# A change to a kernel

A Trainium2 kernel in raw Bass. Each change is traced through the code before it is run; then its result is given, and at the end why.

## The inputs

From the reference program:

~~~python
D_MODEL = 1024
BATCH = 1
SEQ = 1024
DEPTH = 1
A_HEADS = 4
A_QK_DIM = 64
A_WIDTH = A_HEADS * 2 * A_QK_DIM
Q_BLOCK = 128
N_BUCKETS = 32
MAX_DISTANCE = 128
B_HEADS = 4
B_HEAD_DIM = 64
B_WIDTH = B_HEADS * B_HEAD_DIM
B_DECAY_LORA = 64
B_AAA_LORA = 64
B_GATE_LORA = 128
B_LNX_EPS = 64e-5
C_GROUPS = 4
C_GROUP_DIM = 64
C_WIDTH = C_GROUPS * C_GROUP_DIM
CHUNK = 128
A_COLS = 3 * A_WIDTH
B_COLS = 3 * B_WIDTH + B_DECAY_LORA + B_AAA_LORA + B_GATE_LORA
C_COLS = 2 * C_WIDTH
IN_COLS = A_COLS + B_COLS + C_COLS
MIX_WIDTH = A_WIDTH + B_WIDTH + C_WIDTH
N_EXPERTS = 64
TOP_K = 8
N_GROUPS = 8
TOPK_GROUPS = 4
EXPERTS_PER_GROUP = N_EXPERTS // N_GROUPS
D_EXPERT = 256
D_SHARED = 256
ROUTED_SCALE = 2.5
EXPERT_BLOCK = 256
RMS_EPS = 1e-6
kernel_name = 'hybrid_diffattn_rwkv7_gmlp_moe_block'
~~~

The reference program's inputs, by name, type and shape:

~~~text
x: float32 [1, 1024, 1024]
c: float32 [1, 1024]
w_ada: float32 [1, 1024, 6144]
b_ada: float32 [1, 6144]
norm_pre_mix: float32 [1, 1024]
norm_post_mix: float32 [1, 1024]
norm_pre_ffn: float32 [1, 1024]
norm_post_ffn: float32 [1, 1024]
w_in: float32 [1, 1024, 3072]
w_out: float32 [1, 1024, 1024]
rel_bias_table: float32 [32, 4]
diff_lambda: float32 [1, 4, 64]
diff_subln: float32 [1, 128]
rwkv_mu: float32 [1, 1024]
rwkv_w0: float32 [1, 256]
rwkv_w2: float32 [1, 64, 256]
rwkv_a0: float32 [1, 256]
rwkv_a2: float32 [1, 64, 256]
rwkv_g2: float32 [1, 128, 256]
rwkv_k_k: float32 [1, 256]
rwkv_k_a: float32 [1, 256]
rwkv_r_k: float32 [1, 4, 64]
rwkv_lnx_g: float32 [1, 256]
rwkv_lnx_b: float32 [1, 256]
gmlp_ln_g: float32 [1, 256]
gmlp_ln_b: float32 [1, 256]
gmlp_w_s: float32 [1, 4, 128, 128]
gmlp_b_s: float32 [1, 4, 128]
router_w: float32 [1, 1024, 64]
router_bias: float32 [1, 64]
exp_w1: float32 [1, 64, 1024, 256]
exp_w3: float32 [1, 64, 1024, 256]
exp_w2: float32 [1, 64, 256, 1024]
shared_w1: float32 [1, 1024, 256]
shared_w3: float32 [1, 1024, 256]
shared_w2: float32 [1, 256, 1024]
~~~

## The kernel

This version passes the check below. Parts that the changes do not touch are left out, as marked.

~~~python
import concourse.bass as bass
from concourse import mybir
from contextlib import ExitStack
import math
import numpy as np
F32 = mybir.dt.float32
F32R = mybir.dt.float32r
ALU = mybir.AluOpType
ACT = mybir.ActivationFunctionType
AX = mybir.AxisListType
P = 128
D = 1024
S = 1024
NT = S // P
# ... lines 15 to 31 left out
class Steps:
    def __init__(self, eng, sem):
        self.eng, self.sem, self.n = eng, sem, 0
# ... lines 35 to 38 left out
    def restart(self):
        self.eng.sem_inc(self.sem, 1)
        self.eng.sem_clear(self.sem)
        self.n = 0
def project(nc, io, dr, keep):
# ... lines 44 to 50 left out
    with ExitStack() as ctx:
        sb = lambda n, s, dt=F32: ctx.enter_context(nc.sbuf_tensor(n, s, dt))
        spent = keep["spent"]
        def sem(n):
            spent.append(ctx.enter_context(nc.semaphore(n)))
            return spent[-1]
        hT = [sb(f"hT_{n}", [P, KC, S], F32R) for n in ("high", "low")]
        hT_at = (nc.sbuf_base + 31) // 32 * 32 - 2 * KC * S * 4
        w_at = hT_at + 2 * KC * S * 4
# ... lines 60 to 72 left out
        bank = [ctx.enter_context(nc.psum_tensor(f"pbank{n}", [P, BANK], F32)) for n in range(8)]
# ... lines 74 to 100 left out
        x_rstd, xn_ready, x_mm, hT_high, hT_low = sem("x_rstd"), [sem(f"xn_ready{b}") for b in range(2)], sem("x_mm"), sem("hT_high_done"), sem("hT_low_done")
# ... lines 102 to 114 left out
        block = ctx.enter_context(nc.Block())
        @block.sync
        def _(sp):
# ... lines 118 to 146 left out
            sp.wait_ge(x_mm, 2 * KC)
# ... lines 148 to 166 left out
            for h in range(AH):
                src = bass.AP(by_dist.tensor, h * P * 3 * P + P - 1, [[3 * P - 1, P], [1, 2 * P]])
# ... lines 169 to 175 left out
        def _(pool):
# ... lines 177 to 189 left out
            pool.wait_ge(x_mm, KC)
# ... lines 191 to 200 left out
        def _(act):
# ... lines 202 to 205 left out
            def split(g, i):
                act.wait_ge(w_in[g % 2][i], g // 2 * 16 + 16)
                act.copy(w_high[g % 2][:, pieces[i], :], w_raw[g % 2][:, pieces[i], :]).then_inc(high_done, 1)
# ... lines 209 to 215 left out
            for i in range(4):
                split(0, i)
# ... lines 218 to 223 left out
            for b in range(2):
                for k in range(KC):
                    if b == 0:
                        act.wait_ge(mod_ready, 1 + k // 4)
                    act.wait_ge(x_mm, b * KC + k + 1)
# ... lines 229 to 239 left out
            def evacuate(u):
# ... lines 241 to 245 left out
                if g == Z:
                    act.copy(z[:, n, :], src[:]).then_inc(proj_read, 1)
                elif g == V:
# ... lines 249 to 254 left out
                    act.copy(keep["v"][:, n, :], src[:]).then_inc(proj_read, 1)
                else:
# ... lines 257 to 263 left out
                    else:
                        act.copy(dst, src[:]).then_inc(proj_read, 1)
            for u in range(6 * UNITS):
                g, n = u // UNITS, u % UNITS
                if n % 2 == 1 and g < 5:
                    if g >= 1 and n == 1:
                        act.wait_ge(proj_mm, g * UNITS)
                    split(g + 1, n // 2)
# ... lines 272 to 282 left out
        def _(dve):
            step = Steps(dve, dve_step)
            tt, ts, stt = dve.tensor_tensor, dve.tensor_scalar, dve.scalar_tensor_tensor
# ... lines 286 to 294 left out
            step.then(ts(e_col[:], e_col[:], 1.0, None, ALU.add))
            step.then(dve.reciprocal(e_col[:], e_col[:]))
            step.then(tt(cond[:], c, e_col[:], ALU.mult))
            def ada_add(part, k, src):
                a = acc[part % 2][:]
                if k == 0:
                    q = ts(a, src, cond[:, 0:1], None, ALU.mult)
# ... lines 302 to 305 left out
            def ada_first_add(n, cs, k):
                a, src = acc[0][:, cs], ada_first[k][:, cs]
                dve.wait_ge(ada_in[n][k], 16)
                if k == 0:
                    q = ts(a, src, cond[:, 0:1], None, ALU.mult)
# ... lines 311 to 331 left out
            for b in range(2):
                for k in range(KC):
                    if b == 0 and k == KC - 1:
                        dve.wait_ge(x_rstd, 2)
                        for t in range(4, NT):
                            ts(x[t], x[t], xs[:, 2, t:t + 1], None, ALU.mult).then_inc(xn_ready[1], 1)
# ... lines 338 to 342 left out
                    else:
                        step.then(ts(zt[:], h_bank(b, k)[:], scale[:, k:k + 1], shift[:, k:k + 1], ALU.mult, ALU.add))
# ... lines 345 to 349 left out
            def gelu_arg(t):
                dve.wait_ge(proj_read, t + 1)
                step.then(tt(zt[:], z[:, t, :], z[:, t, :], ALU.mult))
                step.then(ts(zt[:], zt[:], GELU_3, GELU_1, ALU.mult, ALU.add))
                step.then(tt(zt[:], zt[:], z[:, t, :], ALU.mult))
                ts(zt[:], zt[:], -80.0, None, ALU.max).then_inc(arg_ready, 1)
            def gelu(t):
                v = z[:, t, CW:2 * CW]
                dve.wait_ge(e_ready, t + 1)
                step.then(ts(zt[:], zt[:], 1.0, None, ALU.add))
# ... lines 360 to 362 left out
                step.then(ts(st[:, 1:2], st[:, 0:1], -1.0 / CW, None, ALU.mult))
                ts(v, v, st[:, 1:2], None, ALU.add).then_inc(var_in, 1)
# ... lines 365 to 417 left out
            def bias_of(h):
                dve.wait_ge(bias_mm, h + 1)
                step.then(dve.tensor_copy(st[:, 0:1], ps_s[:, 0:1]))
                ts(bias_rows[:, h, :], ps_s[:, 0:3 * P], st[:, 0:1], None, ALU.subtract).then_inc(bias_rows_ready, 1)
# ... lines 422 to 434 left out
        def _(pe):
# ... lines 436 to 449 left out
            def transpose_x(b, k):
# ... lines 451 to 455 left out
                q.then_inc(x_mm, 1)
# ... lines 457 to 535 left out
def attend(nc, io, dr, keep):
    with ExitStack() as ctx:
        sb = lambda n, s: ctx.enter_context(nc.sbuf_tensor(n, s, F32))
        cleared, keep["spent"] = keep["spent"], []
        spent = keep["spent"]
        def sem(n):
            spent.append(ctx.enter_context(nc.semaphore(n)))
            return spent[-1]
# ... lines 544 to 546 left out
        p = [[sb(f"p{b}{m}", [P, (S, S // 2)[b]]) for m in range(2)] for b in range(2)]
        attn = [sb(f"attn{b}", [P, (S, S // 2)[b]]) for b in range(2)]
# ... lines 549 to 552 left out
        ps_long = ctx.enter_context(nc.psum_tensor("ps_long", [P, 2, S], F32))
        ps_short = ctx.enter_context(nc.psum_tensor("ps_short", [P, 2, S // 2], F32))
        ps_s = (ps_long, ps_short)
        ps_t, ps_o = (ctx.enter_context(nc.psum_tensor(n, [P, BANK], F32)) for n in ("ps_attnT", "ps_o"))
# ... lines 557 to 567 left out
        block = ctx.enter_context(nc.Block())
# ... lines 569 to 586 left out
        def _(act):
# ... lines 588 to 598 left out
            def copy_half(i, x):
# ... lines 600 to 603 left out
                act.copy(aT[i % 2][:, a:z, :], ps_t[:, 0:(z - a) * P].rearrange("p (a n) -> p a n", n=P)).then_inc(t_read, 1)
# ... lines 605 to 624 left out
        def _(dve):
            step = Steps(dve, dve_step)
            tt, ts, stt = dve.tensor_tensor, dve.tensor_scalar, dve.scalar_tensor_tensor
# ... lines 628 to 639 left out
            def lambdas():
# ... lines 641 to 645 left out
                step.then(ts(gain[:], gain[:], 1.0 - LAMBDA_INIT, None, ALU.mult))
                dve.wait_ge(lam_exp, 1)
                step.then(tt(lam[:, 0:1], lam[:, 3:4], lam[:, 2:3], ALU.subtract))
                step.then(ts(lam[:, 0:1], lam[:, 0:1], -LAMBDA_INIT, None, ALU.add))
# ... lines 650 to 712 left out
class Chunk:
    def __init__(self, sb, j):
# ... lines 715 to 725 left out
        self.ys, self.yq, self.yo = f("y", BW), f("y_sq", BW), f("y_out", BW)
# ... lines 727 to 737 left out
def rwkv(nc, io, dr, keep):
    HALF = math.exp(-0.5)
    with ExitStack() as ctx:
        sb = lambda n, s: ctx.enter_context(nc.sbuf_tensor(n, s, F32))
        cleared, keep["spent"] = keep["spent"], []
        spent = keep["spent"]
        def sem(n):
            spent.append(ctx.enter_context(nc.semaphore(n)))
            return spent[-1]
        bank = [ctx.enter_context(nc.psum_tensor(f"bank{n}", [P, BANK], F32)) for n in range(8)]
# ... lines 748 to 763 left out
        y_out = [sem(f"y_out{j}") for j in range(2)]
# ... lines 765 to 772 left out
        ta_mm, taT_ready, U_mm, U_ready, state_mm, state_ready, Y_mm, y_copy, y_var, y_rstd, y_ready = (sem(n) for n in (
            "ta_mm", "taT_ready", "U_mm", "U_ready", "state_mm", "state_ready", "Y_mm", "y_copy", "y_var", "y_rstd", "y_ready"))
# ... lines 775 to 791 left out
        at_mm = lambda c, k, e: (c * 7 + k) * 2 + e + 1
# ... lines 793 to 797 left out
        block = ctx.enter_context(nc.Block())
        @block.sync
        def _(sp):
            sp.wait_ge(keep["rwkv_in"], 16 * 14)
            sp.sem_inc(ready, 1)
            def store(c):
                sp.wait_ge(y_ready, c + 1)
                sp.dma_start(dr["ymix"][c * P:(c + 1) * P, AW:AW + BW], chunk[c % 2].yo[:]).then_inc(y_out[c % 2], 16)
# ... lines 806 to 808 left out
            for t in range(2):
                sp.wait_ge(y_out[t], 16)
# ... lines 811 to 814 left out
            for j in range(2):
                sp.wait_ge(y_out[j], 16 * NT // 2)
        @block.gpsimd
        def _(pool):
# ... lines 819 to 832 left out
            def bonus_value(c):
                w = chunk[c % 2]
                pool.wait_ge(bonus, c + 1)
                if c >= 2:
                    pool.wait_ge(y_ready, c - 1)
# ... lines 838 to 849 left out
        def _(act):
# ... lines 851 to 856 left out
            def copy_pow(c, k, e):
                dst = (pow2, pow4, pow8, None, pow2, pow4)[k]
                act.wait_ge(inv_mm, at_mm(c, k, e))
                if k in (2, 5):
                    q = act.copy(dst[:, e, 0], copies(e)[:, 0:2 * SUB].rearrange("p (h n) -> p h n", h=2))
                else:
                    q = act.copy(dst[:, e], copies(e)[:, 0:4 * SUB].rearrange("p (a h n) -> p a h n", a=2, h=2))
                if k == 4:
                    q = act.copy(rhs_half(chunk[c % 2], e), rhs_sums(e))
                q.then_inc(inv_copy, 1)
            def copy_taT(c):
                act.wait_ge(ta_mm, c + 1)
                act.copy(chunk[c % 2].taT[:], pair(bank[7][:, 2 * P:4 * P])).then_inc(taT_ready, 1)
# ... lines 870 to 882 left out
            def copy_ops(c):
                w = chunk[c % 2]
                act.wait_ge(ops_mm, c + 1)
                act.copy(arT_of[c % 3][:], bank[4][:].rearrange("p (a b n) -> p a b n", a=2, b=2))
                act.copy(w.bkT[:], bank[5][:].rearrange("p (a b n) -> p a b n", a=2, b=2)).then_inc(opsT_ready, 1)
            def copy_y(c):
                act.wait_ge(Y_mm, c + 1)
                if c >= 2:
                    act.wait_ge(y_ready, c - 1)
                act.copy(chunk[c % 2].ys[:], bank[7][:, 0:BW]).then_inc(y_copy, 1)
# ... lines 893 to 900 left out
            def new_state(c, u):
# ... lines 902 to 906 left out
                for e in range(2):
                    q = act.copy(new[half(e), :, e, :], Sx[(i + 1) % 2][half(e)])
# ... lines 909 to 914 left out
            def lr_sigmoid(c):
                act.wait_ge(lr_args, c + 1)
                act.copy(chunk[c % 2].lr[:, 0:64], mixed[c][:, 3 * BW + 64:3 * BW + 128])
                sigmoid(chunk[c % 2].lr[:, 64:256], lr_sig)
            def copy_lrT(c):
                act.wait_ge(lr_mm, c + 1)
                act.copy(chunk[c % 2].lrT[:], bank[6][:, 0:2 * P]).then_inc(lrT_ready, 1)
            def copy_gate(c):
                act.wait_ge(lora_mm, c + 1)
                if c >= 6:
                    act.wait_ge(y_ready, c - 5)
                act.copy(gate[c % 6][:], bank[7][:, 0:BW]).then_inc(g_ready, 1)
            def copy_X(c):
# ... lines 928 to 930 left out
                act.copy(chunk[c % 2].rhs[:, 1, :], bank[7][:, BW:2 * BW]).then_inc(X_ready, 1)
# ... lines 932 to 989 left out
        def _(dve):
            step = Steps(dve, dve_step)
            tt, ts, stt = dve.tensor_tensor, dve.tensor_scalar, dve.scalar_tensor_tensor
# ... lines 993 to 998 left out
            dve.sem_inc(state_ready, 1)
            dve.wait_ge(ready, 1)
            def add(c, k, e):
                w = chunk[c % 2]
                dst, src = (w.inv[:, heads(e), :], sums(e)) if k < 4 else (rhs_half(w, e), rhs_sums(e))
                dve.wait_ge(inv_mm, at_mm(c, k, e))
                tt(dst, dst, src, ALU.add).then_inc(inv_add, 1)
            def lr_arguments(c):
# ... lines 1007 to 1009 left out
                ts(w.lr[:, 64:128], p[:, 3 * BW:3 * BW + 64], 2.0, -80.0, ALU.mult, ALU.max)
                ts(w.lr[:, 128:256], p[:, 3 * BW + 128:], -80.0, None, ALU.max).then_inc(lr_args, 1)
# ... lines 1012 to 1015 left out
            def wa_argument(c):
# ... lines 1017 to 1019 left out
                ts(w.wa[:], w.wa[:], -80.0, None, ALU.max).then_inc(wa_ready, 1)
# ... lines 1021 to 1025 left out
            def kk_sum(c):
# ... lines 1027 to 1029 left out
                ts(s[:, 0, :], s[:, 0, :], 1e-24, None, ALU.max).then_inc(kk_ss, 1)
# ... lines 1031 to 1100 left out
            def y_final(c):
# ... lines 1102 to 1106 left out
                if c >= 2:
                    dve.wait_ge(y_out[c % 2], c // 2 * 16)
                tt(w.yo[:], w.ys[:], w.vb[:], ALU.add).then_inc(y_ready, 1)
# ... lines 1110 to 1365 left out
                    state(c - 1, 1)
                    Y(c - 1)
                if here(c + 2):
                    transpose_lr(c + 2)
                if here(c + 1):
                    grams(c + 1)
                if here(c + 2):
                    lora(c + 2)
                if here(c):
                    inverse(c, 5, 1)
                    inverse(c, 6, 0)
                if here(c + 1):
                    A(c + 1)
                    X(c + 1)
                if here(c):
                    inverse(c, 6, 1)
E, F, TOP_K, NG, TOPK_GROUPS = 64, 256, 8, 8, 4
EG = E // NG
# ... lines 1384 to 1390 stand in the diff
W_OUT_AT, RWKV_AT, BIAS_AT = 191 * 1024, 171 * 1024, 202 * 1024
SLOTS_AT = 20640
XG_AT = [118944, 118944 + 4352, 165536, 165536 + 4352]
LISTS = S // P
DROP = -3.0e38
class RouteLane:
    def __init__(self, sb, bank, j):
        f = lambda n, *s: sb(f"{n}{j}", [P, *s])
        self.t0, self.t1, self.p0, self.p1 = bank[4 * j:4 * j + 4]
        self.ym, self.x, self.x2, self.h2, self.ysh = (f(n, D) for n in ("ymix_tile", "x_in", "x2_tile", "h2_tile", "y_shared"))
        self.yT = None if j == 0 else f("ymixT", KC, P)
        self.h2T = f("h2T", KC, P)
        self.sq = f("squares", D) if j == 0 else None
        self.h2T_high = None if j == 0 else sb("h2T_high1", [P, KC, P], F32R)
        self.st = f("norm_stats", 8)
        self.sc, self.bi, self.cand, self.left, self.sel, self.rw = (f(n, E) for n in (
            "scores", "biased", "candidates", "left", "selected", "route_w"))
# ... lines 1408 to 1410 left out
        self.dest = sb(f"list_dest{j}", [P, TOP_K], mybir.dt.int32)
        self.sg, self.acts, self.aT = f("sh_sig", F), f("sh_act", F), f("sh_actT", FC, P)
def norm_route_experts(nc, io, dr, keep, out):
    with ExitStack() as ctx:
        ends = {}
        def sb(n, s, dt=F32):
            made = ctx.enter_context(nc.sbuf_tensor(n, s, dt))
            ends[n] = nc.sbuf_base
            return made
        sem = lambda n: ctx.enter_context(nc.semaphore(n))
        cleared = keep["spent"]
        banks = ctx.enter_context(nc.psum_tensor("rbank", [P, 8, BANK], F32))
        bank = [banks[:, n, :] for n in range(8)]
        ident, upper, w_out, seen, tab, lists = (keep[n] for n in ("ident", "upper", "w_out", "seen", "tab", "list_ids"))
# ... lines 1425 to 1431 left out
        ones, strict, before = sb("ones", [P, P]), sb("strict", [P, P]), sb("group_before", [P, NG, NG])
# ... lines 1433 to 1447 left out
        thr, iota_b, slot_step, iota_c, empty = sb("thresholds", [E, 8]), sb("iota_b", [P, NB]), sb("slot_step", [E, P]), sb("iota_c", [P, 1]), sb("empty_row", [P, 1])
        cnt, more, nblk, end, ind, nbc = sb("counts", [E, 1]), sb("more", [E, 8]), sb("n_blocks", [E, 1]), sb("end", [E, 1]), sb("ended", [E, NB]), sb("nbc", [E, P])
        row_f, row, list_rows = sb("list_row_f", [P, 1]), sb("list_row", [P, 1], mybir.dt.int32), sb("list_rows", [P, P])
        ps_a, ps_b, ps_c = lane[0].t0, lane[0].t1, lane[1].t0
# ... lines 1452 to 1455 left out
        ym_in, acc_out, idx, idx_ready = keep["ym_in"], keep["acc_out"], keep["idx"], keep["idx_ready"]
        yT_high, yT_low, wo_high, wo_low, ws_high, ws_low, h2T_cast, h2T_low = (sem(n) for n in (
            "r_yT_high", "r_yT_low", "r_wo_high", "r_wo_low", "r_ws_high", "r_ws_low", "r_h2T_high", "r_h2T_low"))
        half_mm, yT_mm, proj_mm, up_mm, hT_mm, pos_mm, route_mm, aT_mm, down_mm = (sem(n) for n in (
# ... lines 1460 to 1464 left out
        sched_mm, sched_sums, sched_ends, row_ready, rows_in, rows_T, tab_done = (sem(n) for n in (
            "s_mm", "s_sums", "s_ends", "s_row_ready", "s_rows_in", "s_rows_T", "s_tab"))
        wt_done, first_in = sem("r_weights"), sem("s_first_in")
        first = sb("first_list", [P, 1])
        w13_in, xg_in = keep["w13_in"], keep["xg_in"]
        keep["x2_out"], keep["tab_done"], keep["rbank"] = x2_out, tab_done, banks
        stage = experts(nc, io, dr, keep, out, ctx)
# ... lines 1472 to 1478 left out
        PIECES = [(which, slice(half * KC // 2, (half + 1) * KC // 2)) for which in range(2) for half in range(2)]
        block = ctx.enter_context(nc.Block())
        @block.sync
        def _(sp):
# ... lines 1483 to 1500 left out
            sp.dma_start(dr["h2"][S:S + P, 0:D], lane[0].ysh[:]).then_inc(zero_out, 16)
            sp.dma_start(dr["h2"][S:S + P, D:], lane[0].ysh[:, 0:E]).then_inc(zero_out, 16)
            sp.dma_start(dr["acc"][S:S + P, :], lane[0].ysh[:]).then_inc(zero_out, 16)
            sp.dma_start(dr["lists"], io["c_lists"]).then_inc(lists_in, 16)
            for r in range(-1, NT + 2):
# ... lines 1506 to 1509 left out
                if r == NT:
                    for j in range(2):
                        sp.wait_ge(lists_out[j], nth(NT) * TOP_K)
                    sp.dma_start(first[:], dr["lists"][0:1, :].rearrange("r p -> p r")).then_inc(first_in, 16)
# ... lines 1514 to 1538 left out
        def _(pool):
# ... lines 1540 to 1544 left out
            for t in range(NT):
                w = lane[t % 2]
                pool.wait_ge(pos_done, t + 1)
                for n in range(TOP_K):
                    pool.indirect_dma_start(flat, bass.IndirectOffsetOnAxis(ap=w.dest[:, n:n + 1], axis=0), ids[:, t:t + 1], None).then_inc(lists_out[t % 2], 16)
# ... lines 1550 to 1554 left out
            pool.indirect_dma_start(list_rows[:], None, dr["lists"], bass.IndirectOffsetOnAxis(ap=row[:], axis=0)).then_inc(rows_in, 16)
# ... lines 1556 to 1561 left out
            for n in range(4):
                pool.wait_ge(idx_ready, n + 1)
                pool.indirect_dma_start(keep["xg"][n][:], None, dr["h2"], bass.IndirectOffsetOnAxis(ap=idx[n][:, 1:2], axis=0),
                                         bounds_check=S - 1, oob_is_err=False).then_inc(xg_in[n], 16)
            stage["gpsimd"](pool)
        @block.scalar
        def _(act):
# ... lines 1569 to 1571 left out
            def y_cast(t):
                w, high = lane[t % 2], y_parts(t)[0]
                act.wait_ge(yT_mm, t + 1)
                act.copy(high[:, 0:4, :], k4(w.t0[:]))
                act.copy(high[:, 4:8, :], k4(w.t1[:])).then_inc(yT_high, 1)
# ... lines 1577 to 1593 left out
            def h_copy(t):
                w = lane[t % 2]
                act.wait_ge(hT_mm, t + 1)
                if t >= 2:
                    act.wait_ge(up_mm, t - 1)
                act.copy(w.h2T[:, 0:4, :], k4(w.t0[:]))
                act.copy(w.h2T[:, 4:8, :], k4(w.t1[:])).then_inc(h2T_done, 1)
            def h_cast(t):
                act.wait_ge(h2T_done, t + 1)
                act.copy(h2T_s[t % 2][0][:], lane[t % 2].h2T[:]).then_inc(h2T_cast, 1)
# ... lines 1604 to 1613 left out
            def shared_out(t):
# ... lines 1615 to 1619 left out
                for n, src in enumerate((w.p0, w.p1)):
                    act.wait_ge(down_mm, 2 * t + n + 1)
                    act.copy(w.ysh[:, n * BANK:(n + 1) * BANK], src[:]).then_inc(ysh_done, 1)
            def split_first():
                act.wait_ge(w13_in[0], 64)
                for which, k in PIECES:
                    act.copy(stage["w13_s"][0][0][:, which, k], stage["w13"][:, 0, which, k]).then_inc(stage["w_high"], 1)
            y_cast(0)
            for k in range(KC):
                act.copy(w_out_s[0][:, k, :], w_out[:, k, :]).then_inc(wo_high, 1)
            y_cast(1)
            for r in range(-1, NT - 2):
# ... lines 1632 to 1645 left out
                if r == 0:
                    act.wait_ge(weights_in, 16 * 4)
                    for which, k in PIECES:
                        act.copy(ws13_s[0][:, which, k], ws13[:, which, k]).then_inc(ws_high, 1)
# ... lines 1650 to 1672 left out
        def _(dve):
            step = Steps(dve, dve_step)
            tt, ts, stt = dve.tensor_tensor, dve.tensor_scalar, dve.scalar_tensor_tensor
# ... lines 1676 to 1713 left out
            def shared_arg(t):
                w = lane[t % 2]
                dve.wait_ge(up_mm, t + 1)
                ts(w.sg[:], w.p1[:, 0:F], -80.0, None, ALU.max).then_inc(arg_done, 1)
# ... lines 1718 to 1730 left out
            def logits(t):
                w = lane[t % 2]
                dve.wait_ge(route_mm, t + 1)
                ts(w.sc[:], w.t1[:, 0:E], -80.0, None, ALU.max).then_inc(logit_done, 1)
            def score_groups(t):
                w = lane[t % 2]
                dve.wait_ge(exp_done, t + 1)
                step.then(ts(w.sc[:], w.sc[:], 1.0, None, ALU.add))
# ... lines 1739 to 1744 left out
            def choose(t):
# ... lines 1746 to 1752 left out
                step.then(ts(w.gr[:], w.gr[:], TOPK_GROUPS - 0.5, None, ALU.is_lt))
                step.then(ts(w.gs[:], w.gr[:], -NEG, NEG, ALU.mult, ALU.add))
# ... lines 1755 to 1760 left out
                ts(w.sel[:], w.left[:], DROP, None, ALU.is_equal).then_inc(sel_done, 1)
            def weigh(t):
# ... lines 1763 to 1766 left out
                step.then(ts(w.ws[:, 1:2], w.ws[:, 0:1], 1e-20, None, ALU.add))
# ... lines 1768 to 1770 left out
                ts(w.wt[:], w.rw[:], w.ws[:, 2:3], ROUTED_SCALE, ALU.mult, ALU.mult).then_inc(wt_done, 1)
            def places(t):
# ... lines 1773 to 1778 left out
                step.then(dve.max(w.top[:], w.left[:]))
                step.then(tt(seen[:], seen[:], w.sel[:], ALU.add))
                ts(w.dest[:], w.top[:], -1.0, None, ALU.add).then_inc(pos_done, 1)
            def block_counts():
                dve.wait_ge(sched_mm, 1)
                step.then(dve.tensor_copy(cnt[:], ps_a[0:E, 0:1]))
                step.then(ts(more[:], thr[:], cnt[:], None, ALU.is_lt))
                step.then(dve.tensor_reduce(nblk[:], more[:], AX.X, ALU.add))
                dve.tensor_copy(nbc[:], nblk[:].to_broadcast([E, P])).then_inc(sched_sums, 1)
            def block_ends():
                dve.wait_ge(sched_mm, 2)
                step.then(dve.tensor_copy(end[:], ps_b[0:E, 0:1]))
                ts(ind[:], iota_b[0:E, :], end[:], None, ALU.is_ge).then_inc(sched_ends, 1)
            def block_rows():
                dve.wait_ge(sched_mm, 3)
                step.then(stt(row_f[:], ps_b[:, 2 * E:2 * E + 1], float(LISTS), iota_c[:], ALU.mult, ALU.add))
                step.then(tt(row_f[:], row_f[:], ps_b[:, 2 * E + 1:2 * E + 2], ALU.subtract))
                ts(row[:], row_f[:], float(E * LISTS), None, ALU.min).then_inc(row_ready, 1)
# ... lines 1797 to 1804 stand in the diff
                step.then(dve.tensor_copy(lists[:, 0:P], ps_c[:, 0:P]))
                for j in range(1, 4):
                    dve.tensor_copy(idx[j][:, 1:2], lists[:, j:j + 1]).then_inc(idx_ready, 1)
            def first_row():
                dve.wait_ge(first_in, 16)
                dve.tensor_copy(idx[0][:, 1:2], first[:]).then_inc(idx_ready, 1)
            def split_first(pieces):
                for n in pieces:
                    which, k = PIECES[n]
                    dve.wait_ge(stage["w_high"], n + 1)
                    tt(stage["w13_s"][0][1][:, which, k], stage["w13"][:, 0, which, k], stage["w13_s"][0][0][:, which, k],
                       ALU.subtract).then_inc(stage["w_low"], 1)
            y_rest(0)
            for k in range(KC):
                dve.wait_ge(wo_high, k + 1)
                tt(w_out_s[1][:, k, :], w_out[:, k, :], w_out_s[0][:, k, :], ALU.subtract).then_inc(wo_low, 1)
            y_rest(1)
            for r in range(-1, NT - 2):
# ... lines 1823 to 1842 left out
                if r == 0:
                    for n, (which, k) in enumerate(PIECES):
                        dve.wait_ge(ws_high, n + 1)
                        tt(ws13_s[1][:, which, k], ws13[:, which, k], ws13_s[0][:, which, k], ALU.subtract).then_inc(ws_low, 1)
# ... lines 1847 to 1893 left out
        def _(pe):
# ... lines 1895 to 1938 left out
            def up(t, steps):
# ... lines 1940 to 1952 left out
                if steps[-1] == KC - 1:
                    q.then_inc(up_mm, 1)
# ... lines 1955 to 2028 left out
            mm(ps_b[0:E, 0:1], upper[0:E, 0:E], nblk[:], start=True, stop=True).then_inc(sched_mm, 1)
            up(NT - 1, range(4, KC))
            pe.wait_ge(sched_ends, 1)
            mm(ps_b[:, E:2 * E], nbc[:], upper[0:E, 0:E], start=True, stop=True)
            mm(ps_a[:, 0:NB], ones[0:E, :], ind[:], start=True, stop=True)
            mm(ps_b[:, 2 * E:2 * E + 1], ind[:, 0:P], ones[0:E, 0:1], start=True, stop=True)
            mm(ps_b[:, 2 * E + 1:2 * E + 2], ind[:, 0:P], nblk[:], start=True, stop=True)
            mm(ps_a[:, NB:2 * NB], slot_step[:], ind[:], start=True, stop=True).then_inc(sched_mm, 1)
# ... lines 2037 to 2043 left out
def experts(nc, io, dr, keep, out, ctx):
    DE = D + E
    sem = lambda n: ctx.enter_context(nc.semaphore(n))
    ident, tab, lists, tab_done, x2_out = keep["ident"], keep["tab"], keep["list_ids"], keep["tab_done"], keep["x2_out"]
# ... lines 2048 to 2052 left out
    idx, xg, acc_out = keep["idx"], keep["xg"], keep["acc_out"]
# ... lines 2054 to 2059 left out
    small = xg23 + 2 * row + 5 * D * 4
    w13_at = W_OUT_AT - P * 4
    xT = [at("xT_high", [P, KC, P], y1_at + D * 4, F32R), at("xT_low", [P, KC, P], small - D * 4, F32R)]
    w13_s = [[at(f"w13_{n}0", [P, 2, KC, F], w13_at + j * 4 * D * 4, F32R) for j, n in enumerate(("high", "low"))],
             [at("w13_high1", [P, 2, KC, F], half1, F32R), at("w13_low1", [P, 2, KC, F], xg23 + 2 * row, F32R)]]
    y = [at("y_rows0", [P, D], half1 + 4 * D * 4), at("y_rows1", [P, D], y1_at)]
    assert half1 + 5 * D * 4 <= xg23
    aT_s = [at("actT_high", [P, FC, P], w13_at + 8 * D * 4, F32R), keep["actT_low"]]
    wslot = [at(f"slot_w{j}", [P, 1], small + j * 32) for j in range(4)]
    assert small + 4 * 32 <= w13_at and w13_at + 8 * D * 4 + FC * P * 4 < 224 * 1024
    banks = keep["rbank"]
    k8 = lambda x: x.rearrange("p b (k n) -> p (b k) n", k=KC // 2)
    ps_x, ps_y, ps_h = banks[:, 0:2, :], banks[:, 2:4, :], banks[:, 4, :]
    ps_a = banks[:, 5, 0:FC * P].rearrange("p (k n) -> p k n", k=FC)
    list_turns = lists[:, 0:NB // 4 * 4].rearrange("p (n c) -> p c n", c=4)
    held = sem("held")
    w13_in, w2_in = keep["w13_in"], keep["w2_in"]
    w13_ready, w2_ready = sem("w13_ready"), sem("w2_ready")
# ... lines 2078 to 2086 stand in the diff
    acc_post = [nc.alloc_sbuf_tensor_at(f"acc_post{t}", [P, D], F32, offset=W_OUT_AT + t * D * 4) for t in range(NT)]
    squares = [nc.alloc_sbuf_tensor_at(f"acc_squares{n}", [P, D], F32, offset=half1 + n * D * 4) for n in range(2)]
# ... lines 2089 to 2095 stand in the diff
        return eng.value_load(tab[0:1, bass.ds(n, 1)], min_val=0, max_val=E - 1)
    def slot_of(eng, n):
        return eng.value_load(tab[0:1, bass.ds(n + NB, 1)], min_val=0, max_val=SLOTS - 1)
    def sync(sp):
        def load(e, s, turn, after):
            if after is not None:
                sp.wait_ge(w_low, sp.value_load(tab[0:1, bass.ds(after + ENDS4, 1)], min_val=4, max_val=4 * BLOCKS))
            if after is not None or s >= PREFETCHED:
                load_up(sp, io, keep, e, s)
            if after is not None or s:
                before = (s - 1) % SLOTS
                sp.wait_ge(w2_in[before], turn * 32 + (32 if s else 0))
                sp.sem_inc(w2_ready, 1)
            if after is not None:
                sp.wait_ge(d_low, sp.value_load(tab[0:1, bass.ds(after + ENDS, 1)], min_val=1, max_val=BLOCKS))
            if after is not None or s >= PREFETCHED:
                load_down(sp, io, keep, e, s)
            sp.wait_ge(w13_in[s], turn * 64 + 64)
            sp.sem_inc(w13_ready, 1)
        for s in range(SLOTS):
            load(s, s, 0, None)
        sp.wait_ge(tab_done, 1)
        with sp.Fori(1, E // SLOTS) as i:
            for s in range(SLOTS):
                load(i * SLOTS + s, s, i, i * SLOTS + s - SLOTS)
        sp.wait_ge(w2_in[SLOTS - 1], E // SLOTS * 32)
        sp.sem_inc(w2_ready, 1)
        for half in range(2):
            sp.wait_ge(w_low, sp.value_load(tab[0:1, ENDS4 + E - SLOTS + 1 + half:ENDS4 + E - SLOTS + 2 + half], min_val=4, max_val=4 * BLOCKS))
            for t in range(4 * half, 4 * half + 4):
# ... lines 2126 to 2132 stand in the diff
            sp.wait_ge(sums, t + 1)
            sp.dma_start(out[0][t * P:(t + 1) * P, :], x2[t]).then_inc(outs, 16)
        sp.wait_ge(outs, 16 * NT)
# ... lines 2136 to 2179 stand in the diff
        def silu(n):
            act.wait_ge(up_mm, n + 1)
            act.activation(sg[:], ps_h[:, 0:F], ACT.Silu).then_inc(silu_done, 1)
        def y_copy(n, j):
# ... lines 2184 to 2208 stand in the diff
        act.wait_ge(w_low, (nb + 3) // 4 * 16 + 8)
        for t in range(NT):
            act.wait_ge(acc_in[t], 16)
            f_after.then(act.activation(squares[t % 2][:], acc_tile[t][:], ACT.Square, accum_out=f_st[:, t, 0:1]))
            f_after.then(act.activation(f_st[:, t, 1:2], f_st[:, t, 0:1], ACT.Ln, scale=1.0 / D, bias=keep["eps"][:, 0:1]))
            act.activation(f_st[:, t, 2:3], f_st[:, t, 1:2], ACT.Exp, scale=-0.5).then_inc(f_rstd, 1)
    def vector(dve):
# ... lines 2216 to 2225 stand in the diff
                                  ALU.subtract).then_inc(w_low, 2)
# ... lines 2227 to 2234 stand in the diff
            dve.wait_ge(x_copied, n + 1)
            dve.tensor_tensor(xT[1][:], k8(ps_x), xT[0][:], ALU.subtract).then_inc(x_low, 1)
        def activate(n, j):
# ... lines 2238 to 2256 stand in the diff
        dve.wait_ge(keep["post_in"], 16)
        def times_post(t):
            dve.wait_ge(acc_in[t], 16)
            dve.tensor_tensor(acc_post[t][:], acc_tile[t][:], post[:], ALU.mult).then_inc(posted, 1)
        times_post(0)
        for t in range(NT):
            if t + 1 < NT:
                times_post(t + 1)
            dve.wait_ge(keep["x2_in"][t // 4], 64)
            dve.wait_ge(posted, t + 1)
            dve.wait_ge(f_rstd, t + 1)
            dve.scalar_tensor_tensor(x2[t], acc_post[t][:], f_st[:, t, 2:3], x2[t], ALU.mult, ALU.add).then_inc(sums, 1)
    def tensor(pe):
        pe.wait_ge(tab_done, 1)
        nb = n_blocks(pe)
        pe.sem_inc(dn_mm, 1)
        def x_transpose(n, j, turn):
            pe.wait_ge(xg_in[j], turn * 16 + 16)
            for k in range(KC):
                q = pe.transpose(ps_x[:, k // 4, (k % 4) * P:(k % 4 + 1) * P], xg[j][:, 0:D].rearrange("p (c k) -> p k c", k=KC)[:, k, :], ident[:])
            q.then_inc(x_mm, 1)
        def up(n, par):
            pe.wait_ge(x_copied, n + 1)
            pe.wait_ge(w_high, n * 4 + 4)
            up_pass(n, par, 0, 0)
            pe.wait_ge(w_low, n * 4 + 4)
            up_pass(n, par, 0, 1)
            pe.wait_ge(x_low, n + 1)
            up_pass(n, par, 1, 0).then_inc(up_mm, 1)
        def up_pass(n, par, a, z):
            for k in range(KC):
                q = pe.matmul(ps_h.rearrange("p (a n) -> p a n", a=2), xT[a][:, k, :], w13_s[par][z][:, :, k, :],
                              start=(k + a + z == 0), stop=(k == KC - 1 and a == 1))
            return q
        def down(n):
            pe.wait_ge(y_ready, n + 1)
            pe.wait_ge(d_high, n + 1)
            down_pass(0, 0)
            pe.wait_ge(aT_ready, n + 1)
            down_pass(1, 0)
            pe.wait_ge(d_low, n + 1)
            down_pass(0, 1).then_inc(dn_mm, 1)
# ... lines 2299 to 2305 left out
        pe.wait_ge(idx_ready, 4)
        up(0, 0)
        x_transpose(1, 1, 0)
        with pe.Fori(0, TURNS) as i:
            with pe.If(nb > i * 4):
                for j in range(4):
                    b = i * 4 + j
                    pe.wait_ge(act_ready, b + 1)
                    for k in range(FC):
                        q = pe.transpose(ps_a[:, k, :], sg[:].rearrange("p (c k) -> p k c", k=FC)[:, k, :], ident[:])
                    q.then_inc(at_mm, 1)
# ... lines 2317 to 2321 left out
def load_up(eng, io, keep, e, s):
    w13 = keep["w_experts"][:, s, 0:2 * KC * F].rearrange("p (a k f) -> p a k f", a=2, k=KC)
    for which, name in enumerate(("exp_w1", "exp_w3")):
        view = io[name][0].rearrange("e (p k) f -> e p k f", p=P)[bass.ds(e, 1)].squeeze(0)
        for half in range(2):
            k = slice(half * KC // 2, (half + 1) * KC // 2)
            eng.dma_start(w13[:, which, k], view[:, k, :]).then_inc(keep["w13_in"][s], 16)
def load_down(eng, io, keep, e, s):
    w2 = keep["w_experts"][:, s, 2 * KC * F:].rearrange("p (k d) -> p k d", k=FC)
    view = io["exp_w2"][0].rearrange("e (p k) d -> e p k d", p=P)[bass.ds(e, 1)].squeeze(0)
    for half in range(FC):
        eng.dma_start(w2[:, half], view[:, half, :]).then_inc(keep["w2_in"][s], 16)
def t5_buckets(n):
    exact = N_BUCKETS // 2
    nf = np.maximum(n, 1).astype(np.float32)
    large = exact + (np.log(nf / exact) / math.log(MAX_DISTANCE / exact) * (N_BUCKETS - exact)).astype(np.int32)
    return np.where(n < exact, n, np.minimum(large, N_BUCKETS - 1))
def constants():
# ... lines 2340 to 2349 left out
    return {
# ... lines 2351 to 2359 left out
        "c_thresholds": f(np.broadcast_to([-1] + [P * n for n in range(1, S // P)], (E, 8))),
        "c_iota_b": f(np.arange(NB)[None, :]),
# ... lines 2362 to 2365 left out
        "c_empty": f(S + np.arange(P)[:, None]),
        "c_lists": f(np.broadcast_to(S + np.arange(P)[None, :], (E * LISTS + 1, P))),
        "c_list_at": f(np.arange(E)[None, :] * S + 1),
        "c_halves": f(-math.exp(-0.5) * np.concatenate([s < SUB, s >= SUB], 1)),
    }
def build(nc, io, out, dr):
    with ExitStack() as ctx:
        sb = lambda n, s: ctx.enter_context(nc.sbuf_tensor(n, s, F32))
        w2_high = ctx.enter_context(nc.sbuf_tensor("w2_high", [P, FC, D], F32R))
        keep = {"spent": [], "w2_high": w2_high, "ident": sb("ident", [P, P])}
        keep["upper_at"] = nc.sbuf_base
        keep["upper"] = sb("upper", [P, P])
        keep["eps"] = sb("eps", [P, 4])
        with ExitStack() as qkv:
            for n, s in (("qT", [P, AH, S]), ("kT", [P, AH, S]), ("v", [P, NT, AW])):
                keep[n] = qkv.enter_context(nc.sbuf_tensor(n, s, F32))
            keep["bias"] = nc.alloc_sbuf_tensor_at("bias", [P, AH, 2 * P], F32, offset=BIAS_AT)
            project(nc, io, dr, keep)
            keep["rwkv_in"] = ctx.enter_context(nc.semaphore("rwkv_in"))
            at, keep["rwkv"] = RWKV_AT, {}
            for n, s in (("wa0", [P, 2 * BW]), ("k_k", [P, BW]), ("k_a", [P, BW]), ("r_k", [P, BW]), ("lnx_g", [P, BW]),
                         ("lnx_b", [P, BW]), ("wa2", [P, 2 * BW]), ("g2", [P, BW]), ("mask4", [P, 4, SUB]), ("masks", [P, 4, SUB]), ("cum_m", [P, P]),
                         ("halves_m", [P, 2])):
                keep["rwkv"][n] = nc.alloc_sbuf_tensor_at(n, s, F32, offset=at)
                at += 4 * math.prod(s[1:])
            keep["mixed"] = [nc.alloc_sbuf_tensor_at(f"p_mixed{j}", [P, B_COLS], F32, offset=MIXED_AT + j * B_COLS * 4) for j in range(NT)]
            attend(nc, io, dr, keep)
        for n, s in (("seen", [P, E]), ("list_ids", [P, NB])):
            keep[n] = sb(n, s)
# ... lines 2395 to 2401 stand in the diff
        keep["idx"] = [ctx.enter_context(nc.sbuf_tensor(f"idx{j}", [P, 2], mybir.dt.int32)) for j in range(4)]
        keep["xg_in"], keep["acc_out"] = ([ctx.enter_context(nc.semaphore(f"{n}{j}")) for j in range(m)] for n, m in (("xg_in", 4), ("acc_out", 2)))
        keep["xg"] = [nc.alloc_sbuf_tensor_at(f"gathered{j}", [P, D + E], F32, offset=XG_AT[j]) for j in range(4)]
        for n in ("w13_in", "w2_in"):
            keep[n] = [ctx.enter_context(nc.semaphore(f"{n}{s}")) for s in range(SLOTS)]
        keep["w_out"] = nc.alloc_sbuf_tensor_at("w_out", [P, KC, D], F32, offset=W_OUT_AT)
        rwkv(nc, io, dr, keep)
        keep["post_in"], keep["x2_in"] = ctx.enter_context(nc.semaphore("post_in")), [ctx.enter_context(nc.semaphore(f"x2_kept_in{n}")) for n in range(2)]
        slots_at = (nc.sbuf_base + 31) // 32 * 32
        assert slots_at <= SLOTS_AT
        free_at, slots_at = slots_at, SLOTS_AT
        keep["w_experts"] = nc.alloc_sbuf_tensor_at("w_experts", [P, SLOTS, 3 * KC * F], F32, offset=slots_at)
        keep["parts_at"] = slots_at
        assert slots_at + SLOTS * 3 * KC * F * 4 <= XG_AT[0]
        keep["post2"] = nc.alloc_sbuf_tensor_at("post2", [P, D], F32, offset=slots_at + (3 * KC + 2 * KC) * F * 4)
        keep["x2"] = [nc.alloc_sbuf_tensor_at(f"x2_kept{half}", [P, 4, D], F32, offset=slots_at + (1 + half) * 3 * KC * F * 4) for half in range(2)]
        keep["acc_at"] = [slots_at + n * D * 4 for n in (0, 1, 2, 3, 4, 5, 11, 16, 17)]
        with nc.sbuf_tensor("w_prefetched", [P, (SLOTS_AT - free_at) // 4 + PREFETCHED * 3 * KC * F], F32):
# ... lines 2420 to 2425 left out
def kernel(**inputs):
# ... lines 2427 to 2433 left out
    out = nc.dram_tensor("out_x", (1, S, D), F32, kind="ExternalOutput").ap()
    dr = {
        "rows": nc.dram_tensor("rows", (1, 6 * D), F32).ap(),
        "mixed": nc.dram_tensor("mixed", (S, B_COLS), F32).ap(),
        "bias_by_dist": nc.dram_tensor("bias_by_dist", (AH, P, 3 * P), F32).ap(),
        "x2": nc.dram_tensor("x2", (S, D), F32).ap(),
        "h2": nc.dram_tensor("h2", (S + P, D + E), F32).ap(),
        "lists": nc.dram_tensor("lists", (E * LISTS + 1, P), F32).ap(),
        "acc": nc.dram_tensor("acc", (S + P, D), F32).ap(),
        "ymix": nc.dram_tensor("ymix", (S, D), F32).ap(),
# ... lines 2444 to 2447 left out
~~~

## The check

Each version is built for the chip and then run in the instruction-level simulator with its race detector on. The run must end, and the outputs must be finite and agree with the reference within bounds. A version can fail by a data race, a semaphore race, a deadlock, NaN or inf, wrong values, a read of memory that it has not written, or a refusal by the build. The simulator fills memory that was never written with NaN and refuses most reads of bytes that still belong to an earlier tile. The race detector takes semaphore waits and drains, with what follows from them, as order. Queue order serves between TensorE's matmuls and transposes, except in the row-tile case below; on another engine it does not order a compute instruction's write after an earlier compute instruction's read, whatever the distance. It also counts as data races, when nothing orders them, two engines on one PSUM bank and 32-partition quadrant, reads included; two matmuls from different row tiles of one tiling mode into one bank and quadrant; and two Pool instructions in which different Q7 cores both read or both write the same 16 partitions, the cores being counted from each operand's start partition. A wait on an engine's compute instruction covers its earlier compute instructions. Most reads of SBUF or PSUM bytes last written under another tensor's name are refused, padding included.

## Change 1, to the kernel above

~~~diff
--- before.py
+++ after.py
@@ -1384,7 +1384,7 @@
 FC = F // P
 ROUTED_SCALE = 2.5
 BLOCKS = E + (S * TOP_K - E) // P
-NB = BLOCKS + 6
+NB = BLOCKS + 9
 SLOTS, PREFETCHED = 4, 2
 MIXED_AT = 111 * 1024
 YMIX_AT = 165536
@@ -1797,8 +1797,9 @@
                 e_raw, slot = (ps_a[:, n * NB:(n + 1) * NB] for n in range(2))
                 ts(tab[0:1, 0:NB], e_raw[0:1, :], E - 1.0, None, ALU.min)
                 dve.tensor_copy(tab[0:1, NB:2 * NB], slot[0:1, :])
-                dve.tensor_copy(tab[0:1, 2 * NB:2 * NB + E], ps_b[0:1, E:2 * E])
-                ts(tab[0:1, 2 * NB + E:2 * NB + 2 * E], ps_b[0:1, E:2 * E], 4.0, None, ALU.mult).then_inc(tab_done, 1)
+                dve.memset(tab[0:1, 2 * NB:2 * NB + 1], 0)
+                dve.tensor_copy(tab[0:1, 2 * NB + 1:2 * NB + 1 + E], ps_b[0:1, E:2 * E])
+                ts(tab[0:1, 2 * NB + 1 + E:2 * NB + 1 + 2 * E], ps_b[0:1, E:2 * E], 4.0, None, ALU.mult).then_inc(tab_done, 1)
                 step.then(dve.tensor_copy(lists[:, P:NB], empty[:].to_broadcast([P, NB - P])))
             def first_rows():
                 dve.wait_ge(rows_T, 1)
@@ -2078,9 +2079,10 @@
     w_high, w_low, x_low = sem("w_high"), sem("w_low"), sem("x_low")
     aT_high, d_high, d_low = sem("aT_high"), sem("d_high"), sem("d_low")
     xg_in, idx_ready = keep["xg_in"], keep["idx_ready"]
-    x_mm, x_copied, xw_ready, up_mm, silu_done, act_ready, at_mm, aT_ready, dn_mm, y_ready, y_out, y_free = (
+    x_mm, x_copied, xw_ready, up_mm, silu_done, act_ready, at_mm, aT_ready, dn_mm, y_ready, y_free = (
         sem(n) for n in ("x_mm", "x_copied", "xw_ready", "up_mm", "silu_done", "act_ready",
-                         "at_mm", "aT_ready", "dn_mm", "y_ready", "e_y_out", "e_y_free"))
+                         "at_mm", "aT_ready", "dn_mm", "y_ready", "e_y_free"))
+    y_out = [sem(f"e_y_out{j}") for j in range(2)]
     TURNS = (BLOCKS + 3) // 4
     post, x2 = keep["post2"], [keep["x2"][t // 4][:, t % 4, :] for t in range(NT)]
     acc_tile = [nc.alloc_sbuf_tensor_at(f"acc_tile{t}", [P, D], F32, offset=keep["acc_at"][t]) for t in range(NT)]
@@ -2089,7 +2091,7 @@
     f_st = nc.alloc_sbuf_tensor_at("f_stats", [P, NT, 3], F32, offset=keep["acc_at"][NT])
     f_step, acc_in = sem("f_act_step"), [sem(f"acc_in{t}") for t in range(NT)]
     f_rstd, posted, sums, outs = sem("f_rstd"), sem("f_posted"), sem("f_sums"), sem("f_out")
-    ENDS, ENDS4 = 2 * NB, 2 * NB + E
+    STARTS, ENDS, ENDS4 = 2 * NB, 2 * NB + 1, 2 * NB + 1 + E
     def n_blocks(eng):
         return eng.value_load(tab[0:1, ENDS + E - 1:ENDS + E], min_val=E, max_val=BLOCKS)
     def expert_of(eng, n):
@@ -2126,7 +2128,10 @@
                 sp.dma_start(keep["x2"][half][:, t % 4, :], dr["x2"][t * P:(t + 1) * P, :]).then_inc(keep["x2_in"][half], 16)
         sp.wait_ge(d_low, sp.value_load(tab[0:1, ENDS + E - SLOTS + 1:ENDS + E - SLOTS + 2], min_val=1, max_val=BLOCKS))
         sp.dma_start(keep["post2"][:], dr["rows"][:, 5 * D:6 * D].partition_broadcast(P)).then_inc(keep["post_in"], 16)
-        sp.wait_ge(y_out, n_blocks(sp) * 16)
+        nb = n_blocks(sp)
+        sp.wait_ge(y_out[0], (nb + 1) // 2 * 16)
+        sp.sem_inc(held, 1)
+        sp.wait_ge(y_out[1], nb // 2 * 16)
         for t in range(NT):
             sp.dma_start(acc_tile[t][:], dr["acc"][t * P:(t + 1) * P, :]).then_inc(acc_in[t], 16)
         for t in range(NT):
@@ -2136,44 +2141,48 @@
     def gpsimd(pool):
         pool.wait_ge(tab_done, 1)
         nb = n_blocks(pool)
-        pool.sem_inc(y_free, 3)
+        pool.sem_inc(y_free, 2)
         def gather(n, j):
+            pool.wait_ge(x_mm, n - 3)
+            pool.wait_ge(xw_ready, n - 3)
             pool.wait_ge(idx_ready, n + 1)
             pool.sem_inc(held, 1)
             pool.indirect_dma_start(xg[j][:], None, dr["h2"], bass.IndirectOffsetOnAxis(ap=idx[j][:, 1:2], axis=0),
                                      bounds_check=S - 1, oob_is_err=False).then_inc(xg_in[j], 16)
         for j in range(2):
             pool.wait_ge(acc_out[j], 8 * NT)
+        gather(4, 0)
         with pool.Fori(0, TURNS) as i:
             with pool.If(nb > i * 4):
                 for j in range(4):
                     b = i * 4 + j
-                    pool.wait_ge(x_mm, b + 1)
-                    pool.wait_ge(xw_ready, b + 1)
-                    gather(b + 4, j)
+                    gather(b + 5, (j + 1) % 4)
+                    first_of = pool.value_load(tab[0:1, bass.ds(expert_of(pool, b) + STARTS, 1)], min_val=0, max_val=BLOCKS)
+                    pool.wait_ge(y_out[j % 2], (i * 2 + j // 2) * 16)
+                    pool.sem_inc(y_free, 1)
                     pool.wait_ge(y_ready, b + 2)
                     pool.sem_inc(held, 1)
-                    pool.wait_ge(y_out, b * 16)
-                    pool.sem_inc(y_free, 1)
+                    pool.wait_ge(y_out[(j + 1) % 2], (first_of + j % 2) // 2 * 16)
                     pool.indirect_dma_start(dr["acc"], bass.IndirectOffsetOnAxis(ap=idx[j][:, 0:1], axis=0), y[j % 2][:], None,
-                                            bounds_check=S - 1, oob_is_err=False, compute_op=ALU.add).then_inc(y_out, 16)
-        pool.wait_ge(y_out, (nb + 3) // 4 * 64)
+                                            bounds_check=S - 1, oob_is_err=False, compute_op=ALU.add).then_inc(y_out[j % 2], 16)
+        for j in range(2):
+            pool.wait_ge(y_out[j], (nb + 3) // 4 * 32)
+            pool.sem_inc(held, 1)
     def scalar(act):
         act.wait_ge(tab_done, 1)
         nb = n_blocks(act)
-        def x_copy(n, j):
+        def x_copy(n, j, e):
             act.wait_ge(x_mm, n + 1)
             act.copy(xT[0][:], k8(ps_x)).then_inc(x_copied, 1)
-            act.copy(wslot[j][:], xg[j][:, bass.ds(expert_of(act, n) + D, 1)]).then_inc(xw_ready, 1)
-        def split(n, par, which):
-            e, w = expert_of(act, n), slot_of(act, n)
+            act.copy(wslot[j][:], xg[j][:, bass.ds(e + D, 1)]).then_inc(xw_ready, 1)
+        def split(par, which, e, w):
             act.wait_ge(w13_ready, e + 1)
             for a in which:
                 act.copy(w13_s[par][0][:, a], w13[:, bass.ds(w, 1), a].squeeze(1)).then_inc(w_high, 2)
-        def down_operands(n):
+        def act_high(n):
             act.wait_ge(at_mm, n + 1)
             act.copy(aT_s[0][:], ps_a).then_inc(aT_high, 1)
-            e, w = expert_of(act, n), slot_of(act, n)
+        def down_high(n, e, w):
             act.wait_ge(w2_ready, e + 1)
             act.wait_ge(dn_mm, n + 1)
             act.copy(w2_s[0][:], w2[:, bass.ds(w, 1)].squeeze(1)).then_inc(d_high, 1)
@@ -2184,25 +2193,32 @@
             act.wait_ge(y_free, n + 3)
             act.wait_ge(dn_mm, n + 2)
             act.copy(y[j % 2][:].rearrange("p (b n) -> p b n", b=2), ps_y).then_inc(y_ready, 1)
-        x_copy(0, 0)
+        first = [(expert_of(act, n), slot_of(act, n)) for n in range(3)]
+        x_copy(0, 0, first[0][0])
         act.wait_ge(x2_out[1], 8 * NT)
-        split(1, 1, range(2))
+        split(1, range(2), *first[1])
         act.wait_ge(acc_out[0], 8 * NT)
         silu(0)
-        x_copy(1, 1)
-        split(2, 0, range(1))
+        x_copy(1, 1, first[1][0])
+        split(0, range(1), *first[2])
         act.wait_ge(acc_out[1], 8 * NT)
         with act.Fori(0, TURNS) as i:
             with act.If(nb > i * 4):
+                block_of = {n: (expert_of(act, i * 4 + n), slot_of(act, i * 4 + n)) for n in (0, 2, 3)}
                 for j in range(4):
                     b = i * 4 + j
-                    down_operands(b)
+                    act_high(b)
+                    down_high(b, *block_of[j])
                     y_copy(b - 1, (j + 3) % 4)
-                    split(b + 2, j % 2, range(1, 2))
+                    split(j % 2, range(1, 2), *block_of[j + 2])
+                    if j == 0:
+                        block_of[1] = expert_of(act, i * 4 + 1), slot_of(act, i * 4 + 1)
+                    else:
+                        block_of[j + 3] = expert_of(act, b + 3), slot_of(act, b + 3)
                     act.wait_ge(act_ready, b + 1)
                     silu(b + 1)
-                    x_copy(b + 2, (j + 2) % 4)
-                    split(b + 3, (j + 1) % 2, range(1))
+                    x_copy(b + 2, (j + 2) % 4, block_of[j + 2][0])
+                    split((j + 1) % 2, range(1), *block_of[j + 3])
         y_copy((nb + 3) // 4 * 4 - 1, 3)
         load_exp_and_ln(nc, act)
         f_after = Steps(act, f_step)
@@ -2216,10 +2232,9 @@
         dve.wait_ge(tab_done, 1)
         nb = n_blocks(dve)
         def indices(i, j):
-            dve.wait_ge(y_free, i * 4 + j + 1)
-            dve.tensor_copy(idx[j][:], list_turns[:, j, bass.ds(i, 2)]).then_inc(idx_ready, 1)
-        def split_rest(n, par, which):
-            w = slot_of(dve, n)
+            dve.wait_ge(y_free, i * 4 + j + 2)
+            dve.tensor_copy(idx[(j + 1) % 4][:], list_turns[:, (j + 1) % 4, bass.ds(i + (j + 1) // 4, 2)]).then_inc(idx_ready, 1)
+        def split_rest(n, par, which, w):
             for a in which:
                 dve.wait_ge(w_high, n * 4 + 2 * a + 2)
                 dve.tensor_tensor(w13_s[par][1][:, a], w13[:, bass.ds(w, 1), a].squeeze(1), w13_s[par][0][:, a],
@@ -2227,8 +2242,7 @@
         def act_rest(n):
             dve.wait_ge(aT_high, n + 1)
             dve.tensor_tensor(aT_s[1][:], ps_a, aT_s[0][:], ALU.subtract).then_inc(aT_ready, 1)
-        def down_rest(n):
-            w = slot_of(dve, n)
+        def down_rest(n, w):
             dve.wait_ge(d_high, n + 1)
             dve.tensor_tensor(w2_s[1][:], w2[:, bass.ds(w, 1)].squeeze(1), w2_s[0][:], ALU.subtract).then_inc(d_low, 1)
         def x_rest(n):
@@ -2238,19 +2252,23 @@
             dve.wait_ge(silu_done, n + 1)
             dve.wait_ge(xw_ready, n + 1)
             dve.scalar_tensor_tensor(sg[:], sg[:], wslot[j][:], ps_h[:, F:2 * F], ALU.mult, ALU.mult).then_inc(act_ready, 1)
+        dve.tensor_copy(idx[0][:], list_turns[:, 0, 0:2]).then_inc(idx_ready, 1)
         x_rest(0)
-        split_rest(1, 1, range(2))
+        split_rest(1, 1, range(2), slot_of(dve, 1))
         activate(0, 0)
         x_rest(1)
         with dve.Fori(0, TURNS) as i:
             with dve.If(nb > i * 4):
+                slots = {n: slot_of(dve, i * 4 + n) for n in (2, 0)}
                 for j in range(4):
                     b = i * 4 + j
-                    split_rest(b + 2, j % 2, range(1))
+                    split_rest(b + 2, j % 2, range(1), slots[j + 2])
                     act_rest(b)
                     indices(i, j)
-                    down_rest(b)
-                    split_rest(b + 2, j % 2, range(1, 2))
+                    down_rest(b, slots[j])
+                    for n in (1, 3) if j == 0 else (j + 3,) if j < 3 else ():
+                        slots[n] = slot_of(dve, i * 4 + n)
+                    split_rest(b + 2, j % 2, range(1, 2), slots[j + 2])
                     activate(b + 1, (j + 1) % 4)
                     x_rest(b + 2)
         dve.wait_ge(y_ready, (nb + 3) // 4 * 4 + 1)
@@ -2395,7 +2413,7 @@
         second_half = (nc.sbuf_base - keep["upper_at"]) // 4
         sb("actT_low_end", [P, P])
         keep["actT_low"] = nc.alloc_sbuf_tensor_at("actT_low", [P, FC, second_half], F32R, offset=keep["upper_at"])[:, :, 0:P]
-        keep["tab"] = ctx.enter_context(nc.sbuf_tensor("tab", [1, 2 * NB + 2 * E], mybir.dt.int32))
+        keep["tab"] = ctx.enter_context(nc.sbuf_tensor("tab", [1, 2 * NB + 1 + 2 * E], mybir.dt.int32))
         keep["ym_in"] = [ctx.enter_context(nc.semaphore(f"ymix_in{j}")) for j in range(2)]
         keep["ymix_first"] = [nc.alloc_sbuf_tensor_at(f"ymix_first{j}", [P, D], F32, offset=YMIX_AT + j * D * 4) for j in range(2)]
         keep["idx_ready"] = ctx.enter_context(nc.semaphore("idx_ready"))
~~~

### Trace

1. Hunks in diff order.
- NB goes from 133 to 136, which sizes `lists`, `ind`, `iota_b` and `ps_a`.
- `tab` gains a zero word before the ends.
- `y_out` splits into two semaphores by parity.
- STARTS, ENDS and ENDS4 are renumbered.
- sp waits on both `y_out` semaphores.
- Pool: y_free starts at 2, each gather runs one block further ahead, and scatters wait by parity and by `first_of`.
- ScalarE: expert and slot loads are hoisted and cached in `block_of`.
- VectorE: `indices` writes idx[(j+1)%4], a new early write fills `idx[0]`, and slots are cached.
- `tab` grows by 7 words in all.

2. Sizes. BLOCKS = 64 + 8128//128 = 127, NB = 136, TURNS = 32. `ps_a[:, NB:2 * NB]` ends at column 272 of 512, inside one bank. `list_turns` is [P, 4, 34]. The last write is i=31, j=3: `bass.ds(32, 2)` reads turns 32 and 33, in range. With 133 there were only 33 turns, so the enlargement is needed. `tab` has 272+1+128 = 401 words, and ENDS4+E = 401 fits. `lists[:, P:NB]` is filled from `empty`, 8 columns. SBUF growth is a few dozen bytes; the layout total is partly left out and cannot be formed.

3. `tab` contents. `dve.memset(tab[0:1, 2 * NB:2 * NB + 1], 0)` sets index 272. ENDS = 273 holds the copy of `ps_b[0:1, E:2 * E]`, and ENDS4 = 337 holds it times four. Thus STARTS+e is 0 for e=0, and the end of e-1 otherwise: the first block of e. The increment of `tab_done` sits on the last write, and a wait covers the earlier ones. Every word is written before its first read.

4. Do two scatter-adds in flight lose additions? The Trainium skill's DMA page says an accumulating DMA may lose another's write to the same bytes. Scatter b waits `y_out[j % 2]` for (2i+j//2)*16 = (b//2)*16, so b-2 has landed. For the other parity, even b waits first_of//2, which is the number of odd blocks below first_of. Odd b waits (first_of+1)//2, the number of even ones. With b=7, first_of=5: three even blocks (0, 2, 4), value 48, correct. Only blocks of the same expert stay unordered, and one expert's list names a token once. Padding indices of S and above fall to `bounds_check=S - 1`. Rows are therefore disjoint. The lists scatter likewise issues eight indirect writes without waits between them.

5. Final counts. sp waits (nb+1)//2*16 on even and nb//2*16 on odd. For nb=101 these are 51 and 50 scatters. Blocks past nb only have empty lists. Pool's own final wait is (nb+3)//4*32 per parity, two per turn. Each parity has one scatter in flight, so a multiple of 16 cannot be met by a mixture.

6. Could the loop deadlock? Pool trip b calls gather(b+5), needing idx_ready ≥ b+6. Four come from the first indices, one from the new early write, and b+1 from `indices` through trip b: total b+6. `indices` for b needs y_free ≥ b+2; Pool gives 2 plus b by the end of trip b-1. Then Pool increments to b+3 once scatter b-2 has landed. `y_copy(b)` needs y_free ≥ b+3 and supplies y_ready b+2. For b=0: idx_ready 6 needs y_free 2, present; `y_copy(-1)` needs 2, present; `y_copy(0)` needs 3, given in trip 0. At b=50, y_copy(50) needs 53 and gets 2+51. At b=127 the post-loop y_copy(127) supplies 129. No cycle appears.

7. Buffer reuse in the loop. `y[n%2]` is rewritten by y_copy(n) after y_free n+3, hence after scatter n-2: closed. idx[(b+1)%4] is rewritten by `indices` b after y_free b+2, so after scatter b-3, whose column 0 it replaces. Its column 1 was read by gather b+1; `x_rest(b + 1)`, earlier on VectorE, waits x_copied, behind x_mm, behind `xg_in`. For b=0 that is `x_rest(1)`, also earlier. xg[(j+1)%4] is refilled by gather(b+5) after x_mm and xw_ready reach b+2, both readers of block b+1. Ordered.

8. Cached registers. ScalarE: block_of starts {0,2,3}; j=0 uses 0, 2, 3 and adds 1; j=1 adds 4, j=2 adds 5, j=3 adds 6, and each key is present at use. Largest block 124+6 = 130 < 136. VectorE: {2,0}, then 1 and 3, then 4 and 5; uses j+2 up to 5. Same values as the removed loads.

9. The new early write: `dve.tensor_copy(idx[0][:], list_turns[:, 0, 0:2]).then_inc(idx_ready, 1)` stands before `x_rest(0)`. It overwrites both columns, column 1 now holding block 4's list. Who still reads column 1? The first gather with n=0: `ap=idx[n][:, 1:2]`, issued by Pool after `idx_ready` ≥ 1, finishing through `xg_in[0]`. Does VectorE know that this gather has finished?

10. Among its printed waits before the write: `tab_done`, set by VectorE itself; `first_in` and `rows_T`, which feed the index writes and precede or run beside the gathers; and `stage["w_high"]` in `split_first`, which ScalarE signals after `w13_in[0]`, before `x_copy(0, ...)`. None follows `xg_in[0]`. The list_rows gather behind `rows_in` is issued by Pool ahead of the four gathers, so `rows_T` proves nothing about gather 0. The first VectorE wait that does is `x_copied` in `x_rest(0)`, one line after the write.

11. In the old code the first full write of `idx[0]` stood inside the loop, after `y_free` and after x_rest(0), so it was ordered. The move took it ahead of both, and no y_free wait covers the new line. Pool reading the offsets at issue would not help: no Pool signal after that gather reaches VectorE first. The tail of the earlier VectorE block (lines 1847 to 1893) is left out, so a wait there cannot be excluded, but none is shown. If the write wins the race, xg[0] would receive block 4's rows, a wrong value; the unordered pair itself would be reported first.

12. Weighing: the parity scheme, counts and table closed. The open place is the write to `idx[0]` column 1 against gather 0's read of it. The expected failure is a data race, with the hidden tail as the main reservation; row-blind treatment of the overlapping scatter-adds would give the same letter.

Verdict before the run: it fails with a data race (chance of passing: 32 in 100).

### Result

The version failed with a data race.

~~~text
RaceCondition: Single-core race (core 0)
WRITE(idx0) without proper synchronization with prior op READ(idx0) that updates xg_in0 to 16, but this WRITE only waited on xg_in0 >= 0.
Prior Instruction I-8765 :  PL DMACopy out=[dt.float32@gathered0_4436_set:[[1088, 128], [1, 1088]]] in=[dt.float32@h2_set:[[1088, 1152], [1, 1088]], dt.int32@idx0_set+1:[[2, 128], [1, 1]], R[Pool_val_1023_8763]] queue=qPoolDynamic mode=Copy oob_is_err=False cce_op=AluOpType.bypass single_packet=False ant_dge_precooked=False  update:S[xg_in0]+=16
Current Instruction I-10762 : DVE TensorCopy out=[dt.int32@idx0_set:[[2, 128], [1, 2]]] in=[dt.float32@list_ids_set:[[136, 128], [4, 2]]]  update:S[idx_ready]++1
~~~

## Trying a fix

Steps 9 to 11 found it: I-10762 is the new DVE write of `idx[0]`, I-8765 the gather's read of `idx0_set+1`, and "xg_in0 >= 0" the missing wait. `x_rest(0)` waits for `x_copied`, behind `x_mm` and `xg_in[0]`, so the write belongs directly after it.

~~~diff
--- before.py
+++ after.py
@@ -2253,6 +2253,6 @@
             dve.wait_ge(xw_ready, n + 1)
             dve.scalar_tensor_tensor(sg[:], sg[:], wslot[j][:], ps_h[:, F:2 * F], ALU.mult, ALU.mult).then_inc(act_ready, 1)
+        x_rest(0)
         dve.tensor_copy(idx[0][:], list_turns[:, 0, 0:2]).then_inc(idx_ready, 1)
-        x_rest(0)
         split_rest(1, 1, range(2), slot_of(dve, 1))
         activate(0, 0)
~~~

The write now follows gather 0 through `xg_in[0]`, `x_mm` and `x_copied`. Count 5 of `idx_ready` still comes before the loop, and `x_rest(0)` needs nothing from `gather(4, 0)`, so no cycle arises. The later `indices` writes already follow their gathers. The remaining risk is a second fault that this one hid, above all the scatter-adds of one expert left in flight together on `acc`, if the detector ignores rows. Chance of passing: 77 in 100.

The patched version passed the check.

The run confirms that the race on `idx[0]` is gone and that no second fault hid behind it in the simulator; the patched version was not run on a chip. The patch cures the fault. The path rests in part on a left-out line, since the call of `x_transpose` for block 0 is not printed; the passing run bears it out. It gives up only that the copy of turns 0 and 1 could run before `x_copied` reaches 1. After `x_rest(1)`, still before the loop, would also serve. The whole change passes with it; no hunk was tested alone.

## Why change 1 failed

The deciding rule is the check's: a compute instruction's write must be ordered, by semaphore waits or drains, after an earlier read by another engine or by a DMA. Before the change, `indices(0, 0)` waited for `y_free` ≥ 1, already met by the starting 3, so `x_rest(0)` was the first wait that protected the offsets. A chip would be exposed too: the Trainium skill's architecture page calls the engines independent and unsynchronised access to the same memory a real hazard.

The trace in hindsight. The forecast before the run was right. Steps 9 and 10 decided it, and they hold: the new copy overwrites column 1, and the first printed VectorE wait that follows from `xg_in[0]` stands one line later.

Steps 11 and 12 kept a reservation over the left-out end of VectorE's earlier block; "xg_in0 >= 0" settles that no wait there covered gather 0. Step 12's other reservation, over scatter-adds of one expert in flight together, did not come true: the patched version keeps the parity scheme of steps 4 and 5 with the same wait values, and it passed.

To carry over. When a write of a reused index buffer is moved earlier, find the wait by which the writing engine knows that the last gather reading those offsets has finished, and check that it stands before the moved write.
